# A change to a kernel

A Trainium2 kernel in raw Bass. Each change is traced through the code before it is run; then its result is given, and at the end why.

## The inputs

From the reference program:

~~~python
D_MODEL = 1024
BATCH = 1
SEQ = 256
DEPTH = 2
N_MIXERS = 4
RMS_EPS = 1e-6
LN_EPS = 1e-5
NEG_INF = -1e30
BIG = 1e9
D_FF = -(-8 * D_MODEL // (3 * 256)) * 256
CONV_WIDTH = 31
NSA_HEAD_DIM = 64
NSA_HEADS = D_MODEL // NSA_HEAD_DIM
NSA_KV_GROUPS = 4
NSA_CMP_BLOCK = 32
NSA_CMP_STRIDE = 16
NSA_SLC_BLOCK = 64
NSA_TOP_N = 16
NSA_LOCAL_BLOCKS = 2
NSA_WINDOW = 512
NSA_Q_CHUNK = 32
NSA_PROJ = NSA_HEADS * NSA_HEAD_DIM + 6 * NSA_KV_GROUPS * NSA_HEAD_DIM + 3 * NSA_HEADS
ROPE_THETA = 500000.0
ROPE_DIMS = NSA_HEAD_DIM // 4
S5_GROUP = 16
S5_STATE = 64
S5_N_GROUPS = D_MODEL // S5_GROUP
POOL_WINDOWS = (2, 4, 8, 16)
POOL_GROUP = D_MODEL // len(POOL_WINDOWS)
N_A_LAYERS = DEPTH // 2
N_B_LAYERS = DEPTH - N_A_LAYERS
N_META = 16
EPS = 1e-6
NEG_INF_2 = -1e30
D_FF_2 = 2816
GLA_HEADS = 4
GLA_DK = D_MODEL // 2 // GLA_HEADS
GLA_DV = D_MODEL // GLA_HEADS
GLA_QK = GLA_HEADS * GLA_DK
GLA_V = GLA_HEADS * GLA_DV
GLA_RANK = 16
GLA_TAU = 16.0
CHUNK = 64
N_Q_HEADS = 16
def setup_inputs(seed=0):
    out = dict(first_inputs(seed))
    for name, value in second_inputs(seed + 1).items():
        if name != "x":
            out[name + "_2"] = value
    return out
def setup_inputs(seed=0):
    import zlib
    import numpy as np
    out = dict(_drawn_inputs(seed))
    spreads = {}
    factors = {'nsa_q_gain': 8.0,
     'nsa_k_gain': 8.0,
     'nsa_cmp_pos': 6.304,
     'nsa_cmp_b1': 5.514,
     'gla_norm_2': 14.813,
     'kv_norm_2': 14.544,
     'swa_sinks_2': 48.154}
    for name, (base, spread) in spreads.items():
        noise = np.random.default_rng([zlib.crc32(name.encode()), seed]).standard_normal(out[name].shape)
        drawn = base * np.exp(spread * noise) if base else spread * noise
        out[name] = __import__('jax').numpy.asarray(drawn.astype(out[name].dtype))
    for name, factor in factors.items():
        out[name] = (out[name] * factor).astype(out[name].dtype)
    return out
~~~

## The kernel

This version passes the check below. Parts that the changes do not touch are left out, as marked.

~~~python
from contextlib import ExitStack
import numpy as np_
import concourse.bass as bass
from concourse import mybir
ALU = mybir.AluOpType
ACT = mybir.ActivationFunctionType
AX = mybir.AxisListType
F32 = mybir.dt.float32
F32R = mybir.dt.float32r
I32 = mybir.dt.int32
P = 128
D = 1024
KD = D // P
SEQ = 256
META = 16
L = SEQ + META
FF = 2816
KF = FF // P
KF_PARTS = -(-KF // KD)
RING = 4
# ... lines 21 to 37 left out
BASE, TILE, SIZE = {}, {}, {}
HALVES = TILES = 0
for _name, _n in STAGES:
    BASE[_name], TILE[_name], SIZE[_name] = HALVES, TILES, _n
# ... lines 42 to 57 left out
def last(name):
# ... lines 59 to 61 left out
        self.slot = b % RING
# ... lines 63 to 66 left out
        self.eng, self.sem, self.n, self.i, self.per, self.at = eng, sem, 0, None, 0, 0
# ... lines 68 to 80 left out
FFN_AFTER = {1: 0, 3: 1, 4: 2, 6: 3, 7: 4, 9: 5}
def build(nc, a, out, upto):
    with ExitStack() as ctx:
        def sb(name, shape, dt=F32):
            return ctx.enter_context(nc.sbuf_tensor(name, shape, dt))
        def sem(name):
            return ctx.enter_context(nc.semaphore(name))
        x = sb("x", [P, KD, L])
        xh, xl = sb("xh", [P, KD, L], F32R), sb("xl", [P, KD, L], F32R)
        sq = sb("sq", [P, KD, L])
        y = sb("y", [P, KD, L])
        sumsq, root, rx, ry = sb("sumsq", [P, L]), sb("root", [P, L]), sb("rx", [P, L]), sb("ry", [P, L])
        hh, hl = sb("hh", [P, KF, L], F32R), sb("hl", [P, KF, L], F32R)
        raw = sb("raw", [P, RING, KD * P])
# ... lines 95 to 111 stand in the diff
        m_hi, m_lo = sem("m_hi"), sem("m_lo")
        out_ok = sem("out_ok")
        dve_step, act_step, pool_step = sem("dve_step"), sem("act_step"), sem("pool_step")
# ... lines 115 to 117 left out
        def c0(u):
            return 0 if 4 <= u <= 7 else META
        def cg(u):
            return max(c0(u), c0(u + 1))
        def norm_of(u, post=False):
# ... lines 123 to 128 stand in the diff
        cv = scr[:, _o:_o + KD * SEQ].rearrange("p (k t) -> p k t", k=KD)
        _o += KD * SEQ
        cw = scr[:, _o:_o + 2 * SEQ].rearrange("p (k t) -> p k t", k=2)
        c_g, c_s, c_v, c_mu, c_d, c_sq, c_var, c_root, c_z, c_w, c_pad, c_tap = (
# ... lines 133 to 140 stand in the diff
            ins.then_inc(c_mu, 1)
            for j in range(KD):
                pe.wait_ge(c_sq, j + 1)
# ... lines 144 to 150 stand in the diff
                act.wait_ge(c_g, j + 1)
                if j >= 2:
                    act.wait_ge(c_v, j - 1)
                nc.scalar.activation(ts[:, j % 2, META:], tg[:, j % 2, META:], ACT.Sigmoid, bias=col("conv_bg", j)).then_inc(c_s, 1)
                ahead(b + 1)
            act.wait_ge(sum_ok, 1)
            for j in range(KD):
                act.wait_ge(c_d, j + 1)
                nc.scalar.activation(sq[:, j, META:], cv[:, j, :], ACT.Square).then_inc(c_sq, 1)
            act.wait_ge(c_var, 1)
            act.wait_ge(rms_ok, 1)
            nc.scalar.activation(root[:, META:], mix[1][:, 0:SEQ], ACT.Sqrt, bias=eps[:, 2:3]).then_inc(c_root, 1)
            for j in range(KD):
                act.wait_ge(c_z, j + 1)
                nc.scalar.activation(cv[:, j, :], cv[:, j, :], ACT.Silu, scale=col("ln_g", j), bias=col("ln_b", j)).then_inc(c_w, 1)
# ... lines 166 to 174 stand in the diff
                nc.vector.tensor_tensor(hl[:, j, META:], cv[:, j, :], hh[:, j, META:].bitcast(F32), ALU.subtract).then_inc(m_lo, 1)
            for j in range(KD):
                b = BASE["conv_in"] + 2 * j
                dve.wait_ge(used, b + 1)
                step(nc.vector.tensor_tensor(tu[:, j % 2, META:], bank("conv_in", 2 * j)[:, 0:SEQ], rx[:, META:], ALU.mult))
                ahead(b)
                dve.wait_ge(used, b + 2)
                nc.vector.tensor_tensor(tg[:, j % 2, META:], bank("conv_in", 2 * j + 1)[:, 0:SEQ], rx[:, META:], ALU.mult).then_inc(c_g, 1)
                dve.wait_ge(c_g, j + 1)
                dve.sem_inc(acc_used, 2)
# ... lines 185 to 304 left out
        def nsa_pool(pool, step):
# ... lines 306 to 311 left out
            for s in (0, 256):
                pool.affine_select(out=nmask[:, s:s + P], in_=nmask[:, s:s + P], compare_op=ALU.is_ge, fill=BIG, base=0,
                                   pattern=[[-1, P]], channel_multiplier=1).then_inc(n_mask, 1)
            for m, fill in ((ncm, BIG), (nc01, 0.0)):
                pool.affine_select(out=m, in_=m, compare_op=ALU.is_ge, fill=fill, base=-31,
# ... lines 317 to 323 stand in the diff
                if m >= 1:
                    pe.wait_ge(n_root, m if m < 6 else m - 3 if m >= 10 else 6)
                nc.tensor.matmul(mean_bank(m)[:, 0:SEQ], bones[:], nsq[:, m % 8, :], start=True, stop=True).then_inc(n_mean, 1)
            def perm(m):
                pe.wait_ge(n_n, m + 1)
                if m >= 2:
# ... lines 330 to 341 stand in the diff
            for m in range(6, 10):
                mean(m)
            pe.wait_ge(n_sig, 1)
            for qt in range(2):
                ins = nc.tensor.transpose(stat[:, P * qt:P * qt + P], tg[:, 1, META + P * qt:META + P * qt + P], ident[:])
# ... lines 347 to 448 left out
            pe.wait_ge(m_lo, 16)
# ... lines 450 to 456 stand in the diff
                    act.wait_ge(n_mean, m - 7)
                nc.scalar.activation(nsq[:, m % 8, :], src, ACT.Square).then_inc(n_sq, 1)
            def rooted(m):
                act.wait_ge(n_mean, m + 1)
                if m >= 2:
                    act.wait_ge(n_n, m - 1)
                s = 1.0 if m < 6 else 64.0
                nc.scalar.activation(nroot[:, m % 2, :], mean_bank(m)[:, 0:SEQ], ACT.Sqrt, scale=s,
                                     bias=eps[:, 0:1] if m < 6 else eps[:, 4:5]).then_inc(n_root, 1)
# ... lines 466 to 506 left out
            for n in range(4):
                h, t = divmod(n, 2)
                act.wait_ge(n_ct, n + 1)
                nc.scalar.activation(npct[:, h, t, :], stat[:, 0:SEQ], ACT.Copy).then_inc(n_cpt, 1)
            for n in range(len(UNITS)):
# ... lines 512 to 516 left out
                nc.scalar.activation(nPT[:, n % 2, :], (acc[3], stat)[n % 2][:, 0:384], ACT.Copy).then_inc(n_ptc, 1)
                if n % 4 == 0 and n:
# ... lines 519 to 533 stand in the diff
                if m:
# ... lines 535 to 538 left out
            def rotated(m):
# ... lines 540 to 545 left out
                nc.vector.tensor_tensor(v, v, nt, ALU.add).then_inc(n_k, 1)
# ... lines 547 to 551 left out
                    ins = nc.vector.tensor_tensor(nk[:, KTILES.index(m), :], bank("nsa_kv", m)[:, 0:SEQ], rx[:, META:], ALU.mult)
# ... lines 553 to 555 left out
                    ins = nc.vector.tensor_tensor(nv[:, VTILES.index(m), :], bank("nsa_kv", m)[:, 0:SEQ], rx[:, META:], ALU.mult)
# ... lines 557 to 570 left out
                nc.vector.scalar_tensor_tensor(nq[:, m, :], bank("nsa_q", m)[:, 0:SEQ], -1.0, rx[:, META:],
                                               ALU.mult, ALU.mult).then_inc(n_a, 1)
# ... lines 573 to 661 left out
        g_w, g_tri, g_lr, g_z, g_e, g_ln, g_ls, g_kr, g_b, g_bc, g_qr, g_dif, g_eq = (
            sem("g_" + s) for s in ("w", "tri", "lr", "z", "e", "ln", "ls", "kr", "b", "bc", "qr", "dif", "eq"))
        g_dec, g_v, g_vt, g_vc, g_kt, g_kc, g_r, g_rs, g_att, g_attc, g_kv, g_S, g_o, g_oc = (
            sem("g_" + s) for s in ("dec", "v", "vt", "vc", "kt", "kc", "r", "rs", "att", "attc", "kv", "S", "o", "oc"))
        g_sq, g_mean, g_root, g_f = (sem("g_" + s) for s in ("sq", "mean", "root", "f"))
        TOK = ((0, META), (META, P), (META + P, P))
        CHUNKS = [(0, META, 0, 0)] + [(META + 64 * n, 64, 1 + n // 2, 64 * (n % 2)) for n in range(4)]
        def gla_pool(pool, step):
# ... lines 670 to 673 left out
            step(pool.memset(gtri, 1.0))
# ... lines 675 to 688 stand in the diff
                for n, (s, w) in enumerate(TOK):
                    ins = nc.tensor.matmul((mix + [stat])[h][:, s:s + w], gls[0:w, n, P * h:P * h + P], gtri[0:w, 0:w], start=True, stop=True)
                ins.then_inc(g_b, 1)
            gemm("gla_q", xh, xl, 0, None)
            gemm("gla_v", xh, xl, 0, None)
# ... lines 694 to 712 left out
            def att(c):
                s, w, n, base = CHUNKS[c]
# ... lines 715 to 720 left out
            def kv(c):
                s, w, n, base = CHUNKS[c]
# ... lines 723 to 748 left out
            for h in range(4):
# ... lines 750 to 752 left out
                for v in range(2):
# ... lines 754 to 760 stand in the diff
                nc.scalar.activation(ge[0:w, n, :], mix[n][0:w, :], ACT.Abs).then_inc(g_e, 1)
            for m in range(2):
                ahead(BASE["gla_k"] + m)
            for n, (s, w) in enumerate(TOK):
                act.wait_ge(g_e, n + 1)
                nc.scalar.activation(ge[0:w, n, :], ge[0:w, n, :], ACT.Exp, scale=-1.0).then_inc(g_e, 1)
            act.wait_ge(g_e, 6)
            for n, (s, w) in enumerate(TOK):
                nc.scalar.activation(ge[0:w, n, :], ge[0:w, n, :], ACT.Ln, bias=1.0).then_inc(g_ln, 1)
# ... lines 770 to 803 left out
            for h in range(4):
                act.wait_ge(g_mean, h + 1)
                nc.scalar.activation(gsq[:, 2 * h, :], mix[h % 3][:, 0:L], ACT.Sqrt, scale=4.0, bias=eps[:, 0:1]).then_inc(g_root, 1)
            for m in range(KD):
# ... lines 808 to 817 stand in the diff
                src = bank(name, m)[:, 0:L]
                if scale is None:
                    ins = nc.vector.tensor_tensor(out_, src, rx[:], ALU.mult)
                else:
                    ins = nc.vector.scalar_tensor_tensor(out_, src, scale, rx[:], ALU.mult, ALU.mult)
                ins.then_inc(signal, 1)
                dve.wait_ge(signal, count)
                dve.sem_inc(acc_used, 1)
# ... lines 826 to 858 left out
            def masked(c):
                s, w, n, base = CHUNKS[c]
# ... lines 861 to 868 left out
            for c in range(5):
                if c + 1 < 5:
                    masked(c + 1)
                if c < 4:
# ... lines 873 to 875 left out
                    for h in range(4):
# ... lines 877 to 879 left out
                        else:
                            nc.vector.scalar_tensor_tensor(gS[:, h, :], gS[:, h, :], gdec[:, h, c:c + 1], src, ALU.mult, ALU.add).then_inc(g_S, 1)
                    dve.wait_ge(g_S, 4 * c + 4)
            dve.wait_ge(g_rs, 8)
            def low(m):
                dve.wait_ge(m_hi, 16 + m + 1)
                nc.vector.tensor_tensor(hl[:, m, :], y[:, m, :], hh[:, m, :].bitcast(F32), ALU.subtract).then_inc(m_lo, 1)
# ... lines 887 to 894 left out
                        low(m - 1)
# ... lines 896 to 902 stand in the diff
        svt = area(544).rearrange("p (m t) -> p m t", m=2)
# ... lines 904 to 913 left out
        kv_hi, kv_lo, s_kv, s_q, s_perm, s_k, s_tr, s_v, s_mask, s_nk = (
            sem("s_" + n) for n in ("kvhi", "kvlo", "kv", "q", "perm", "k", "tr", "v", "mask", "nk"))
        s_s, s_min, s_exp, s_es, s_p, s_pt, s_ptc, s_pmc, s_o = (
            sem("s_" + n) for n in ("s", "min", "exp", "es", "p", "pt", "ptc", "pmc", "o"))
        SUNITS = [(j, h) for j in range(KD) for h in range(2)]
        SQ = ((0, 144, 0), (144, 272, P))
        def swa_pool(pool, step):
            pool.wait_ge(m_lo, 24)
            step(pool.memset(smask, 0.0))
            for s in (META, 144 + META + P):
                v = smask[:, s:s + P]
# ... lines 925 to 932 stand in the diff
            dve.wait_ge(kv_hi, k + 1)
            nc.vector.scalar_tensor_tensor(hl[:, k, :], x[:, k, :], col("kv_norm", k), hh[:, k, :].bitcast(F32), ALU.mult, ALU.subtract).then_inc(kv_lo, 1)
        def kv_dve(dve, ahead):
            for m in range(4):
                b = BASE["kv"] + m
                dve.wait_ge(used, b + 1)
                nc.vector.tensor_tensor((sk, svt)[m // 2][:, m % 2, :], bank("kv", m)[:, 0:L], rx[:], ALU.mult).then_inc(s_kv, 1)
# ... lines 940 to 946 stand in the diff
                ins.then_inc(s_perm, 1)
            pe.wait_ge(root_ok, norm_of(8) + 1)
            for kt in range(2):
                for t in range(2):
                    nc.tensor.transpose(stat[:, 256 * kt + P * t:256 * kt + P * t + P], svt[:, t, META + P * kt:META + P * kt + P], ident[:])
# ... lines 952 to 954 left out
            def perm(m):
                pe.wait_ge(s_q, m + 1)
# ... lines 957 to 963 stand in the diff
            pe.wait_ge(acc_used, TILE["swa_q"] + 8)
# ... lines 965 to 999 left out
            for n in range(len(SUNITS) + 1):
# ... lines 1001 to 1003 left out
                    values(n - 1)
# ... lines 1005 to 1011 stand in the diff
            for m in range(KD):
                ahead(BASE["swa_q"] + m)
            def exps(n):
                j, h = SUNITS[n]
                head = 2 * j + h
                act.wait_ge(s_min, n + 1)
                if n >= 2:
                    act.wait_ge(s_pt, n - 1)
                b = 2 * (n % 2)
                for qt, (c, e, q) in enumerate(SQ):
                    nc.scalar.activation(sP[:, n % 2, c:c + e], sS[:, n % 2, c:c + e], ACT.Exp, scale=-1.0, bias=sstat[:, b + qt:b + qt + 1],
                                         accum_out=sstat[:, 8 + b + qt:9 + b + qt]).then_inc(s_exp, 1)
                nc.scalar.activation(sstat[:, 16 + b:18 + b], sstat[:, b:b + 2], ACT.Exp, bias=col("sinks", head)).then_inc(s_es, 1)
            exps(0)
            for n in range(len(SUNITS)):
                if n + 1 < len(SUNITS):
                    exps(n + 1)
                act.wait_ge(s_pt, n + 1)
                if n >= 2:
                    act.wait_ge(s_o, n - 1)
                nc.scalar.activation(sPT[:, n % 2, :], acc[2 + n % 2][:, 0:384], ACT.Copy).then_inc(s_ptc, 1)
                if n % 2 == 0 and n:
# ... lines 1034 to 1043 stand in the diff
                    dve.wait_ge(s_k, i)
                step(nc.vector.tensor_tensor(snt[:, 0:w], mix[1 + i % 2][:, 0:w], sinT[:, tab:], ALU.mult))
                step(nc.vector.tensor_tensor(v, v, cosT[:, tab:], ALU.mult))
                nc.vector.tensor_tensor(v, v, snt[:, 0:w], ALU.add).then_inc(s_k, 1)
# ... lines 1048 to 1050 left out
            for m in range(KD):
                b = BASE["swa_q"] + m
                dve.wait_ge(used, b + 1)
                nc.vector.scalar_tensor_tensor(sq_q[:, m, :], bank("swa_q", m)[:, 0:SEQ], -0.125, rx[:, META:], ALU.mult, ALU.mult).then_inc(s_q, 1)
                dve.wait_ge(s_q, m + 1)
                dve.sem_inc(acc_used, 1)
# ... lines 1057 to 1073 left out
            for n in range(len(SUNITS)):
# ... lines 1075 to 1090 left out
                    dve.wait_ge(s_o, n - 1)
                nc.vector.tensor_copy(sPM[0:META, n % 2, :], (stat, mix[2])[n % 2][0:META, 0:SEQ]).then_inc(s_pmc, 1)
# ... lines 1093 to 1099 stand in the diff
        def _(sp):
            for s in range(RING):
                sp.dma_start(raw[:, s, :], a["w"][s]).then_inc(raw_in[s], 16)
            with sp.Fori(1, HALVES // RING) as i:
                for s in range(RING):
                    sp.wait_ge(w_lo, RING * i - RING + s + 1)
                    sp.dma_start(raw[:, s, :], a["w"][bass.ds(RING * i + s, 1)].rearrange("a p n -> p (a n)")) \
                        .then_inc(raw_in[s], 16)
            for n in range(HALVES // RING * RING, HALVES):
# ... lines 1109 to 1130 stand in the diff
                        step(ins)
# ... lines 1132 to 1150 stand in the diff
                    pe.wait_ge(acc_used, q - 3)
                ks = range(part * KD, min(kt, part * KD + KD))
                for k in ks:
                    if wait:
                        pe.wait_ge(wait[0], wait[1] + k + 1)
                    w = slice((k % KD) * P, (k % KD + 1) * P)
                    for w_part, v_part in ((wh, hi), (wh, lo), (wl, hi)):
                        ins = nc.tensor.matmul(bank(name, t)[:, 0:L - c], w_part[:, h.slot, w], v_part[:, k, c:],
# ... lines 1159 to 1168 stand in the diff
                            b = BASE[name] + t * parts + part
                            q = TILE[name] + t + 4 * i
                            if isinstance(q, int) and q < 4:
# ... lines 1172 to 1208 stand in the diff
        def _(act):
            step = Chain(act, act_step)
            def split(h):
                act.wait_ge(raw_in[h.slot], 16 * h.round + 16)
                if not (isinstance(h.n, int) and h.n < RING):
                    act.wait_ge(used, h.n - RING + 1)
                nc.scalar.activation(wh[:, h.slot, :], raw[:, h.slot, :], ACT.Copy).then_inc(w_hi, 1)
            def ahead(b, i=0):
                if not isinstance(i, int) or b + RING * i + RING < HALVES:
# ... lines 1218 to 1224 stand in the diff
            def squares(src, v, k, c):
# ... lines 1226 to 1238 stand in the diff
                with act.Fori(0, KF // 2) as i:
                    for t in range(2):
                        n = KF * f + t + 2 * i + 1
                        act.wait_ge(f_g, n)
                        nc.scalar.activation(ts[:, t, c:], tg[:, t, c:], ACT.Silu).then_inc(f_s, 1)
# ... lines 1244 to 1274 stand in the diff
            for k in range(KD):
                x_parts(0, k)
            tables_act(act)
            for u in range(0, upto):
                rooted(norm_of(u), c0(u))
                if u == 7:
                    for m in range(4):
                        ahead(BASE["kv"] + m)
                f = FFN_AFTER.get(u)
# ... lines 1284 to 1290 stand in the diff
            def split(h):
                dve.wait_ge(w_hi, h.n + 1)
                nc.vector.tensor_tensor(wl[:, h.slot, :], raw[:, h.slot, :], wh[:, h.slot, :].bitcast(F32),
                                        ALU.subtract).then_inc(w_lo, 1)
            def ahead(b, i=0):
                if not isinstance(i, int) or b + RING * i + RING < HALVES:
                    split(Half(b + RING, i))
            def low_x(u, k):
                if u < upto:
                    c = c0(u)
                    dve.wait_ge(x_hi, 8 * u + k + 1)
                    nc.vector.scalar_tensor_tensor(xl[:, k, c:], x[:, k, c:], col(NEXT_GAIN[u], k),
                                                   xh[:, k, c:].bitcast(F32), ALU.mult, ALU.subtract).then_inc(x_lo, 1)
            def rms(v, c, dst):
                dve.wait_ge(root_ok, v + 1)
                nc.vector.reciprocal(dst[:, c:], root[:, c:]).then_inc(rms_ok, 1)
                dve.wait_ge(rms_ok, v + 1)
# ... lines 1308 to 1321 stand in the diff
                with dve.Fori(0, KF // 2) as i:
                    def low_h(t):
                        dve.wait_ge(f_hi, KF * f + t + 2 * i + 1)
                        nc.vector.tensor_tensor(hl[:, bass.ds(2 * i + t, 1), c:], th[:, t:t + 1, c:],
                                                hh[:, bass.ds(2 * i + t, 1), c:].bitcast(F32), ALU.subtract).then_inc(f_lo, 1)
                    for t in range(2):
                        n = KF * f + t + 2 * i + 1
                        b = BASE[name] + 2 * t
                        dve.wait_ge(used, Half(b, i).n + 1)
                        nc.vector.tensor_tensor(tg[:, t, c:], bank(name, 2 * t)[:, 0:L - c], rx[:, c:], ALU.mult).then_inc(f_g, 1)
                        dve.wait_ge(f_g, n)
                        if t == 1:
                            low_h(0)
                        ahead(b, i)
                        dve.wait_ge(used, Half(b + 1, i).n + 1)
                        step_u = nc.vector.tensor_tensor(tu[:, t, c:], bank(name, 2 * t + 1)[:, 0:L - c], rx[:, c:], ALU.mult)
                        step_u.then_inc(acc_used, 2)
                        ahead(b + 1, i)
                        dve.wait_ge(acc_used, TILE[name] + 4 * i + 2 * t + 2)
                        dve.wait_ge(f_s, n)
                        nc.vector.tensor_tensor(th[:, t, c:], tu[:, t, c:], ts[:, t, c:], ALU.mult).then_inc(f_h, 1)
                    low_h(1)
                name = f"ffn{f}_b"
                for m in range(KD):
                    for part in range(KF_PARTS):
                        b = BASE[name] + m * KF_PARTS + part
                        if part == KF_PARTS - 1:
# ... lines 1349 to 1369 stand in the diff
            for k in range(KD):
                low_x(0, k)
            tables_dve(dve, step)
            for u in range(0, upto):
                rms(norm_of(u), c0(u), rx)
                if u == 7:
                    kv_dve(dve, ahead)
                f = FFN_AFTER.get(u)
# ... lines 1378 to 1384 stand in the diff
    n = w.shape[1]
# ... lines 1386 to 1401 left out
def kernel(upto=10, **t):
# ... lines 1403 to 1412 left out
        "conv_in": _pairs(t["conv_w_in"][0]), "conv_out": _tiles(t["conv_w_out"][0]),
        "nsa_kv": _tiles(nsa[:, 1024:2560]), "nsa_gate": _tiles(nsa[:, 2560:]), "nsa_q": _tiles(nsa[:, hcols]),
        "nsa_out": _tiles(t["nsa_w_out"][0][hcols]),
        "gla_lr": _tiles(gla[:, 3072:]), "gla_k": _tiles(gla[:, 512:1024]), "gla_q": _tiles(gla[:, :512]),
        "gla_v": _tiles(gla[:, 1024:2048]), "gla_r": _tiles(gla[:, 2048:3072]), "gla_out": _tiles(t["gla_w_out_2"][0]),
        "kv": _tiles(t["w_kv_2"]), "swa_q": _tiles(t["swa_w_q_2"][0][:, hcols]), "swa_out": _tiles(t["swa_w_out_2"][0][hcols]),
# ... lines 1419 to 1460 left out
~~~

## The check

Each version is built for the chip and then run in the instruction-level simulator with its race detector on. The run must end, and the outputs must be finite and agree with the reference within bounds. A version can fail by a data race, a semaphore race, a deadlock, NaN or inf, wrong values, a read of memory that it has not written, or a refusal by the build. The simulator fills memory that was never written with NaN and refuses most reads of bytes that still belong to an earlier tile.

## Change 1, to the kernel above

~~~diff
--- before.py
+++ after.py
@@ -95,17 +95,18 @@
         wh, wl = sb("wh", [P, RING, KD * P], F32R), sb("wl", [P, RING, KD * P], F32R)
         par = sb("par", [P, NPAR])
         tg, ts, tu, th = (sb(n, [P, 2, L]) for n in ("tg", "ts", "tu", "th"))
-        ones = sb("ones", [P, P])
+        ones, ones4 = sb("ones", [P, P]), sb("ones4", [P, P])
         eps = sb("eps", [P, 5])
         scr = sb("scr", [P, SCRATCH])
         acc = [ctx.enter_context(nc.psum_tensor(f"acc{i}", [P, 512], F32)) for i in range(4)]
         stat = ctx.enter_context(nc.psum_tensor("stat", [P, 512], F32))
         mix = [ctx.enter_context(nc.psum_tensor(f"mix{i}", [P, 512], F32)) for i in range(3)]
         const_ok = sem("const_ok")
-        in_x, in_par, in_misc = sem("in_x"), sem("in_par"), sem("in_misc")
+        in_x, in_par = sem("in_x"), sem("in_par")
         raw_in = [sem(f"raw_in{i}") for i in range(RING)]
         w_hi, w_lo, used, acc_used = sem("w_hi"), sem("w_lo"), sem("used"), sem("acc_used")
-        x_new, x_hi, x_lo = sem("x_new"), sem("x_hi"), sem("x_lo")
+        x_new = [sem("x_even"), sem("x_odd")]
+        x_hi, x_lo = sem("x_hi"), sem("x_lo")
         sq_new, sum_ok, mean_ok, root_ok, rms_ok = (sem(n) for n in ("sq_new", "sum_ok", "mean_ok", "root_ok", "rms_ok"))
         y_new, t_new = sem("y_new"), sem("t_new")
         f_g, f_s, f_h, f_hi, f_lo = (sem(n) for n in ("f_g", "f_s", "f_h", "f_hi", "f_lo"))
@@ -123,6 +124,10 @@
             return u if u < 5 else 5 + 2 * (u - 5) + (not post)
         def bank(name, t):
             return acc[(TILE[name] + t) % 4]
+        def updated(u, k):
+            return 4 * (u - 1) + k // 2 + 1
+        def halved(v):
+            return v in [norm_of(u, True) for u in (5, 7, 8, 10)]
         mixers = {}
         cu = scr[:, 0:KD * (SEQ + CONV - 1)].rearrange("p (k t) -> p k t", k=KD)
         _o = KD * (SEQ + CONV - 1)
@@ -133,8 +138,9 @@
             sem(n) for n in ("c_g", "c_s", "c_v", "c_mu", "c_d", "c_sq", "c_var", "c_root", "c_z", "c_w", "c_pad", "c_tap"))
         def conv_pool(pool, step):
             pool.memset(cu[:, :, 0:CONV - 1], 0.0).then_inc(c_pad, 1)
-        def conv_pe(pe, gemm):
-            gemm("conv_in", xh, xl, META, (x_lo, 0))
+        def conv_pe(pe, gemm, begin):
+            begin(0, ("conv_in", 0), ("conv_in", 1))
+            gemm("conv_in", xh, xl, META, None, first=2)
             for j in range(KD):
                 pe.wait_ge(c_v, j + 1)
                 ins = nc.tensor.matmul(mix[0][:, 0:SEQ], ones[:], cv[:, j, :], start=(j == 0), stop=(j == KD - 1))
@@ -144,7 +150,7 @@
                 ins = nc.tensor.matmul(mix[1][:, 0:SEQ], ones[:], sq[:, j, META:], start=(j == 0), stop=(j == KD - 1))
             ins.then_inc(c_var, 1)
             gemm("conv_out", hh, hl, META, (m_lo, 0))
-        def conv_act(act, step, ahead, residual, post_norm):
+        def conv_act(act, step, ahead, residual):
             for j in range(KD):
                 b = BASE["conv_in"] + 2 * j
                 ahead(b)
@@ -166,9 +172,8 @@
                 act.wait_ge(c_w, j + 1)
                 nc.scalar.activation(hh[:, j, META:], cv[:, j, :], ACT.Copy).then_inc(m_hi, 1)
             for m in range(KD):
-                ahead(BASE["conv_out"] + m)
-                residual(1, m)
-        def conv_dve(dve, step, ahead, tail, post_norm):
+                residual(1, m, BASE["conv_out"] + m)
+        def conv_dve(dve, step, ahead, tail):
             taps = 0
             def low(j):
                 dve.wait_ge(m_hi, j + 1)
@@ -317,7 +322,7 @@
                                    pattern=[[P, 2], [-16, 16]], channel_multiplier=1).then_inc(n_mask, 1)
             pool.memset(nhk, 0.0).then_inc(n_mask, 1)
             pool.memset(nhv, 0.0).then_inc(n_mask, 1)
-        def nsa_pe(pe, gemm):
+        def nsa_pe(pe, gemm, begin):
             pe.wait_ge(shape_ok, 11)
             def mean(m):
                 pe.wait_ge(n_sq, m + 1)
@@ -330,12 +335,13 @@
                     pe.wait_ge(n_k, m - 1)
                 v = nk[:, m, :] if m < 6 else nq[:, m - 6, :]
                 nc.tensor.matmul(mix[1 + m % 2][:, 0:SEQ], rot[:], v, start=True, stop=True).then_inc(n_perm, 1)
-            gemm("nsa_kv", xh, xl, META, (x_lo, 16))
+            begin(2, ("nsa_kv", 0), ("nsa_kv", 1))
+            gemm("nsa_kv", xh, xl, META, None, first=2)
             gemm("nsa_gate", xh, xl, META, None)
             for m in range(KD):
                 if m < 6:
                     mean(m)
-                gemm("nsa_q", xh, xl, META, None, only=m)
+                gemm("nsa_q", xh, xl, META, None, first=m, last=m + 1)
                 if m < 6:
                     perm(m)
             pe.wait_ge(acc_used, TILE["nsa_q"] + 8)
@@ -450,7 +456,7 @@
             gemm("nsa_out", hh, hl, META, (m_lo, 8))
         def mean_bank(m):
             return mix[0] if m < 6 else acc[(m - 6) % 4]
-        def nsa_act(act, step, ahead, residual, post_norm):
+        def nsa_act(act, step, ahead, residual):
             def squared(m, src, more=None):
                 act.wait_ge(n_a, m + 1)
                 if m >= 8:
@@ -519,15 +525,14 @@
                     attn_hi(act, n // 4 - 1, n_o, n)
             attn_hi(act, KD - 1, n_o, len(UNITS))
             for m in range(KD):
-                ahead(BASE["nsa_out"] + m)
-                residual(3, m)
+                residual(3, m, BASE["nsa_out"] + m)
         def attn_hi(act, j, o, count, idx=1):
             act.wait_ge(o, count)
             nc.scalar.activation(hh[:, j, META:], mix[j % 2][:, 0:SEQ], ACT.Copy).then_inc(m_hi, 1)
         def attn_lo(dve, j, idx=1):
             dve.wait_ge(m_hi, 8 * idx + j + 1)
             nc.vector.tensor_tensor(hl[:, j, META:], mix[j % 2][:, 0:SEQ], hh[:, j, META:].bitcast(F32), ALU.subtract).then_inc(m_lo, 1)
-        def nsa_dve(dve, step, ahead, tail, post_norm):
+        def nsa_dve(dve, step, ahead, tail):
             def normed(m):
                 v = nk[:, m, :] if m < 6 else nq[:, m - 6, :]
                 dve.wait_ge(n_root, m + 1)
@@ -675,14 +680,14 @@
             step(pool.affine_select(out=gtri, in_=gtri, compare_op=ALU.is_ge, fill=0.0, base=0, pattern=[[1, P]], channel_multiplier=-1))
             pool.memset(gtri[0:64, 64:P], 0.0).then_inc(g_tri, 1)
             pool.memset(gatt.rearrange("p b h n -> p (b h n)"), 0.0).then_inc(g_tri, 1)
-        def gla_pe(pe, gemm):
-            gemm("gla_lr", xh, xl, 0, (x_lo, 40))
+        def gla_pe(pe, gemm, begin):
+            begin(5, ("gla_lr", 0), ("gla_k", 0))
             pe.wait_ge(g_w, 32)
             pe.wait_ge(g_lr, 2)
             for n, (s, w) in enumerate(TOK):
                 ins = nc.tensor.matmul(mix[n][0:w, :], ry[0:33, s:s + w], gwg[0:33, :], start=True, stop=True)
             ins.then_inc(g_z, 1)
-            gemm("gla_k", xh, xl, 0, None)
+            gemm("gla_k", xh, xl, 0, None, first=1)
             pe.wait_ge(g_ls, 3)
             pe.wait_ge(g_tri, 2)
             for h in range(4):
@@ -754,7 +759,7 @@
                     ins = nc.tensor.matmul(mix[h % 3][:, 0:L], ones[:], gsq[:, 2 * h + v, :], start=(v == 0), stop=(v == 1))
                 ins.then_inc(g_mean, 1)
             gemm("gla_out", hh, hl, 0, (m_lo, 16))
-        def gla_act(act, step, ahead, residual, post_norm):
+        def gla_act(act, step, ahead, residual):
             ahead(BASE["gla_lr"])
             act.wait_ge(g_z, 1)
             for n, (s, w) in enumerate(TOK):
@@ -808,10 +813,8 @@
                 act.wait_ge(g_f, m + 1)
                 nc.scalar.activation(hh[:, m, :], y[:, m, :], ACT.Copy).then_inc(m_hi, 1)
             for m in range(KD):
-                ahead(BASE["gla_out"] + m)
-                residual(6, m)
-            post_norm(6)
-        def gla_dve(dve, step, ahead, tail, post_norm):
+                residual(6, m, BASE["gla_out"] + m)
+        def gla_dve(dve, step, ahead, tail):
             def evac(name, m, out_, signal, count, scale=None):
                 b = BASE[name] + m
                 dve.wait_ge(used, b + 1)
@@ -896,7 +899,6 @@
             low(7)
             for m in range(KD):
                 tail(6, m, "gla_out", BASE["gla_out"] + m)
-            post_norm(6)
         mixers["pool"][5], mixers["pe"][5], mixers["act"][5], mixers["dve"][5] = gla_pool, gla_pe, gla_act, gla_dve
         at["o"] = 0
         sk = area(544).rearrange("p (m t) -> p m t", m=2)
@@ -925,8 +927,11 @@
                 pool.affine_select(out=v, in_=v, compare_op=ALU.is_ge, fill=BIG, base=0, pattern=[[-1, P]], channel_multiplier=1).then_inc(s_mask, 1)
             v = smask[:, 144 + META:144 + META + P]
             pool.affine_select(out=v, in_=v, compare_op=ALU.is_gt, fill=BIG, base=0, pattern=[[1, P]], channel_multiplier=-1).then_inc(s_mask, 1)
-        def kv_pe(pe, gemm):
-            gemm("kv", hh, hl, 0, (kv_lo, 0))
+        def kv_pe(pe, gemm, opening, mean):
+            opening((("kv", 0), ("kv", 1)), hh, hl, 0, (kv_lo, 0))
+            gemm("kv", hh, hl, 0, None, first=2, last=3)
+            mean(norm_of(7), c0(7))
+            gemm("kv", hh, hl, 0, None, first=3)
         def kv_act(act, k):
             nc.scalar.activation(hh[:, k, :], x[:, k, :], ACT.Copy, scale=col("kv_norm", k)).then_inc(kv_hi, 1)
         def kv_low(dve, k):
@@ -940,7 +945,8 @@
                 dve.wait_ge(s_kv, m + 1)
                 dve.sem_inc(acc_used, 1)
                 ahead(b)
-        def swa_pe(pe, gemm):
+        def swa_pe(pe, gemm, begin):
+            begin(8, ("swa_q", 0), ("swa_q", 1))
             pe.wait_ge(s_kv, 4)
             for m in range(2):
                 ins = nc.tensor.matmul(mix[1 + m][:, 0:L], rot[:], sk[:, m, :], start=True, stop=True)
@@ -957,7 +963,8 @@
                 pe.wait_ge(s_k, m + 1)
                 nc.tensor.matmul(mix[1 + m % 2][:, 0:SEQ], rot[:], sq_q[:, m, :], start=True, stop=True).then_inc(s_perm, 1)
             for m in range(KD):
-                gemm("swa_q", xh, xl, META, (x_lo, 64) if m == 0 else None, only=m)
+                if m >= 2:
+                    gemm("swa_q", xh, xl, META, None, first=m, last=m + 1)
                 if m:
                     perm(m - 1)
             perm(KD - 1)
@@ -1005,7 +1012,7 @@
                 if n < len(SUNITS):
                     turned(n)
             gemm("swa_out", hh, hl, META, (m_lo, 24))
-        def swa_act(act, step, ahead, residual, post_norm):
+        def swa_act(act, step, ahead, residual):
             act.wait_ge(s_tr, 1)
             nc.scalar.activation(sv[:, 0:2, :].rearrange("p a n -> p (a n)"), stat[:, :], ACT.Copy).then_inc(s_v, 1)
             nc.scalar.activation(sv[0:META, 2, :], mix[0][0:META, 0:256], ACT.Copy).then_inc(s_v, 1)
@@ -1034,10 +1041,8 @@
                     attn_hi(act, n // 2 - 1, s_o, n)
             attn_hi(act, KD - 1, s_o, len(SUNITS))
             for m in range(KD):
-                ahead(BASE["swa_out"] + m)
-                residual(9, m)
-            post_norm(9)
-        def swa_dve(dve, step, ahead, tail, post_norm):
+                residual(9, m, BASE["swa_out"] + m)
+        def swa_dve(dve, step, ahead, tail):
             def rotated(i, v, w, tab):
                 dve.wait_ge(s_perm, i + 1)
                 if i:
@@ -1093,7 +1098,6 @@
             attn_lo(dve, KD - 1, 3)
             for m in range(KD):
                 tail(9, m, "swa_out", BASE["swa_out"] + m)
-            post_norm(9)
         mixers["pool"][8], mixers["pe"][8], mixers["act"][8], mixers["dve"][8] = swa_pool, swa_pe, swa_act, swa_dve
         block = ctx.enter_context(nc.Block())
         @block.sync
@@ -1109,22 +1113,26 @@
                 sp.wait_ge(w_lo, n - RING + 1)
                 sp.dma_start(raw[:, n % RING, :], a["w"][n]).then_inc(raw_in[n % RING], 16)
             for k in range(KD):
-                sp.wait_ge(x_new, 8 * upto + k + 9)
+                sp.wait_ge(x_new[k % 2], updated(upto, k))
                 sp.dma_start(out[k], x[:, k, META:]).then_inc(out_ok, 16)
             sp.wait_ge(out_ok, 16 * KD)
         @block.gpsimd
         def _(pool):
             step = Chain(pool, pool_step)
             pool.memset(ones[:], 1.0 / D).then_inc(const_ok, 1)
+            pool.memset(ones4[:], 4.0 / D).then_inc(const_ok, 1)
             for n, v in enumerate((1e-6, 4e-6, 1e-5, HALF_PI, 64e-6)):
                 pool.memset(eps[:, n:n + 1], v).then_inc(const_ok, 1)
             tables_pool(pool, step)
-            def norm_sum(v, c):
+            def norm_sum(v, c, between=()):
+                between = dict(between)
                 pool.wait_ge(sq_new, 8 * v + 2)
                 if v:
                     pool.wait_ge(mean_ok, v)
                 step(pool.tensor_tensor(sumsq[:, c:], sq[:, 0, c:], sq[:, 1, c:], ALU.add))
                 for k in range(2, KD):
+                    if k in between:
+                        between[k]()
                     pool.wait_ge(sq_new, 8 * v + k + 1)
                     ins = pool.tensor_tensor(sumsq[:, c:], sumsq[:, c:], sq[:, k, c:], ALU.add)
                     if k < KD - 1:
@@ -1132,19 +1140,28 @@
                 ins.then_inc(sum_ok, 1)
             def post_update(u):
                 norm_sum(norm_of(u, True), c0(u))
-                for k in range(KD):
+                def add(k):
                     pool.wait_ge(t_new, 8 * (u - 5) + k + 1)
-                    pool.tensor_tensor(x[:, k, c0(u):], x[:, k, c0(u):], y[:, k, c0(u):], ALU.add).then_inc(x_new, 1)
+                    pool.tensor_tensor(x[:, k, c0(u):], x[:, k, c0(u):], y[:, k, c0(u):], ALU.add).then_inc(x_new[0], 1)
+                add(0)
+                add(2)
+                if u < upto and u != 7:
+                    norm_sum(norm_of(u), c0(u), ((2, lambda: add(4)), (3, lambda: add(6))))
+                else:
+                    add(4)
+                    add(6)
+                    if u < upto:
+                        norm_sum(norm_of(u), c0(u))
             for u in range(0, upto + 1):
                 if u in mixers.get("pool", {}):
                     mixers["pool"][u](pool, step)
                 if u >= 5:
                     post_update(u)
-                if u < upto:
+                elif u < upto:
                     norm_sum(norm_of(u), c0(u))
         @block.tensor
         def _(pe):
-            pe.wait_ge(const_ok, 6)
+            pe.wait_ge(const_ok, 7)
             def half(h, q, name, t, part, hi, lo, c, kt, wait):
                 pe.wait_ge(w_lo, h.n + 1)
                 if part == 0 and q is not None:
@@ -1159,10 +1176,10 @@
                                                start=(k == 0 and w_part is wh and v_part is hi),
                                                stop=(k == kt - 1 and w_part is wl))
                 ins.then_inc(used, 1)
-            def gemm(name, hi, lo, c, wait, kt=KD, only=None):
+            def gemm(name, hi, lo, c, wait, kt=KD, first=0, last=None):
                 parts = -(-kt // KD)
+                last = SIZE[name] // parts if last is None else last
                 body = 4 * parts
-                rounds = SIZE[name] // body
                 def tiles(i, ts):
                     for t in ts:
                         for part in range(parts):
@@ -1172,37 +1189,52 @@
                                 q = None
                             half(Half(b, i * parts), q, name, t, part, hi, lo, c, kt,
                                  wait if t == 0 else None)
-                if only is not None:
-                    tiles(0, [only])
-                    return
+                peel = min(4, last) if first else 0
+                tiles(0, range(first, peel))
+                first = max(first, peel)
+                rounds = (last - first) // 4
                 if rounds > 1:
-                    if TILE[name] < 4:
-                        tiles(0, range(4))
-                        with pe.Fori(1, rounds) as i:
-                            tiles(i, range(4))
-                    else:
-                        with pe.Fori(0, rounds) as i:
-                            tiles(i, range(4))
-                elif rounds:
-                    tiles(0, range(4))
-                tiles(0, range(4 * rounds, SIZE[name] // parts))
+                    with pe.Fori(first // 4, first // 4 + rounds) as i:
+                        tiles(i, range(4))
+                    first += 4 * rounds
+                tiles(0, range(first, last))
+            def opening(pair, hi, lo, c, wait):
+                for name, t in pair:
+                    pe.wait_ge(w_lo, BASE[name] + t + 1)
+                    if TILE[name] + t >= 4:
+                        pe.wait_ge(acc_used, TILE[name] + t - 3)
+                for k in range(KD):
+                    pe.wait_ge(wait[0], wait[1] + k + 1)
+                    w = slice(k * P, (k + 1) * P)
+                    for name, t in pair:
+                        slot = (BASE[name] + t) % RING
+                        for w_part, v_part in ((wh, hi), (wh, lo), (wl, hi)):
+                            ins = nc.tensor.matmul(bank(name, t)[:, 0:L - c], w_part[:, slot, w], v_part[:, k, c:],
+                                                   start=(k == 0 and w_part is wh and v_part is hi),
+                                                   stop=(k == KD - 1 and w_part is wl))
+                        if k == KD - 1:
+                            ins.then_inc(used, 1)
             def mean(v, c):
                 pe.wait_ge(sum_ok, v + 1)
                 if v:
                     pe.wait_ge(root_ok, v)
-                nc.tensor.matmul(stat[:, 0:L - c], ones[:], sumsq[:, c:], start=True, stop=True).then_inc(mean_ok, 1)
-            def ffn(f, u):
-                gemm(f"ffn{f}_a", xh, xl, cg(u), (x_lo, 8 * u), KD)
-                gemm(f"ffn{f}_b", hh, hl, cg(u), (f_lo, KF * f), KF)
+                nc.tensor.matmul(stat[:, 0:L - c], (ones4 if halved(v) else ones)[:], sumsq[:, c:], start=True,
+                                 stop=True).then_inc(mean_ok, 1)
+            def begin(u, *pair):
+                opening(pair, xh, xl, cg(u), (x_lo, 8 * u))
+                mean(norm_of(u), c0(u))
             for u in range(0, upto):
-                mean(norm_of(u), c0(u))
+                f = FFN_AFTER.get(u)
                 if u == 7:
-                    kv_pe(pe, gemm)
-                f = FFN_AFTER.get(u)
+                    kv_pe(pe, gemm, opening, mean)
+                    gemm("ffn4_a", xh, xl, cg(u), (x_lo, 8 * u))
+                elif f is not None:
+                    begin(u, (f"ffn{f}_a", 0), (f"ffn{f}_a", 1))
+                    gemm(f"ffn{f}_a", xh, xl, cg(u), None, first=2)
+                else:
+                    mixers["pe"][u](pe, gemm, begin)
                 if f is not None:
-                    ffn(f, u)
-                else:
-                    mixers["pe"][u](pe, gemm)
+                    gemm(f"ffn{f}_b", hh, hl, cg(u), (f_lo, KF * f), KF)
                 if u + 1 >= 5:
                     mean(norm_of(u + 1, True), c0(u + 1))
         @block.scalar
@@ -1218,7 +1250,10 @@
                     split(Half(b + RING, i))
             def x_parts(u, k):
                 c = c0(u)
-                act.wait_ge(x_new, 8 * u + 8 + k + 1 if u else 16)
+                if u:
+                    act.wait_ge(x_new[k % 2], updated(u, k))
+                else:
+                    act.wait_ge(in_x, 16)
                 if u < upto:
                     nc.scalar.activation(xh[:, k, c:], x[:, k, c:], ACT.Copy, scale=col(NEXT_GAIN[u], k)).then_inc(x_hi, 1)
                     squares(x, norm_of(u), k, c)
@@ -1226,13 +1261,6 @@
                 if v:
                     act.wait_ge(sum_ok, v)
                 nc.scalar.activation(sq[:, k, c:], src[:, k, c:], ACT.Square).then_inc(sq_new, 1)
-            def rooted(v, c, post=False):
-                act.wait_ge(mean_ok, v + 1)
-                if v:
-                    act.wait_ge(rms_ok, v)
-                s = 4.0 if post else 1.0
-                nc.scalar.activation(root[:, c:], stat[:, 0:L - c], ACT.Sqrt, scale=s,
-                                     bias=eps[:, 1:2] if post else eps[:, 0:1]).then_inc(root_ok, 1)
             def ffn(f, u):
                 base = BASE[f"ffn{f}_a"]
                 c = cg(u)
@@ -1244,31 +1272,41 @@
                         ahead(base + 2 * t, i)
                         ahead(base + 2 * t + 1, i)
                         act.wait_ge(f_h, n)
-                        act.wait_ge(const_ok, 6)
+                        act.wait_ge(const_ok, 7)
                         nc.scalar.activation(hh[:, bass.ds(2 * i + t, 1), c:], th[:, t:t + 1, c:], ACT.Copy).then_inc(f_hi, 1)
                 base = BASE[f"ffn{f}_b"]
                 for m in range(KD):
-                    for part in range(KF_PARTS):
+                    for part in range(KF_PARTS - 1):
                         ahead(base + m * KF_PARTS + part)
-                    residual(u + 1, m)
-                if u + 1 >= 5:
-                    post_norm(u + 1)
-            def residual(u, m):
+                    residual(u + 1, m, base + m * KF_PARTS + KF_PARTS - 1)
+            def rooted(v, c):
+                act.wait_ge(mean_ok, v + 1)
+                if v:
+                    act.wait_ge(rms_ok, v)
+                nc.scalar.activation(root[:, c:], stat[:, 0:L - c], ACT.Sqrt,
+                                     bias=eps[:, 1:2] if halved(v) else eps[:, 0:1]).then_inc(root_ok, 1)
+            def residual(u, m, b):
+                if m < KD - 1:
+                    ahead(b)
                 if u < 5:
                     x_parts(u, m)
                 else:
                     act.wait_ge(y_new, 8 * (u - 5) + m + 1)
                     squares(y, norm_of(u, True), m, c0(u))
-            def post_norm(u):
-                rooted(norm_of(u, True), c0(u), post=u not in (6, 9))
-                for k in range(KD):
+                if m == KD - 1:
+                    if u >= 5:
+                        rooted(norm_of(u, True), c0(u))
                     if u == 7 and u < upto:
-                        act.wait_ge(x_new, 8 * u + 8 + k + 1)
-                        kv_act(act, k)
-                    x_parts(u, k)
+                        for k in range(KD):
+                            act.wait_ge(x_new[k % 2], updated(u, k))
+                            kv_act(act, k)
+                    if u >= 5:
+                        for k in range(KD):
+                            x_parts(u, k)
+                    ahead(b)
             act.dma_start(par[:], a["par"]).then_inc(in_par, 16)
-            act.dma_start(x[:], a["x"]).then_inc(x_new, 16)
-            act.wait_ge(const_ok, 6)
+            act.dma_start(x[:], a["x"]).then_inc(in_x, 16)
+            act.wait_ge(const_ok, 7)
             for s in range(RING):
                 split(Half(s))
             act.wait_ge(in_par, 16)
@@ -1284,7 +1322,7 @@
                 if f is not None:
                     ffn(f, u)
                 else:
-                    mixers["act"][u](act, step, ahead, residual, post_norm)
+                    mixers["act"][u](act, step, ahead, residual)
         @block.vector
         def _(dve):
             step = Chain(dve, dve_step)
@@ -1308,14 +1346,29 @@
             def post_norm(u):
                 c = c0(u)
                 rms(norm_of(u, True), c, ry)
-                for k in range(KD):
-                    dve.wait_ge(y_new, 8 * (u - 5) + k + 1)
+                def scaled(k):
                     nc.vector.scalar_tensor_tensor(y[:, k, c:], y[:, k, c:], col(POST_GAIN[u], k), ry[:, c:],
                                                    ALU.mult, ALU.mult).then_inc(t_new, 1)
+                def add(k):
+                    if k % 2:
+                        dve.wait_ge(t_new, 8 * (u - 5) + k + 1)
+                        nc.vector.tensor_tensor(x[:, k, c:], x[:, k, c:], y[:, k, c:], ALU.add).then_inc(x_new[1], 1)
+                for k in range(4):
+                    scaled(k)
+                    if k:
+                        add(k - 1)
+                add(3)
                 for k in range(KD):
                     if u == 7 and u < upto:
                         kv_low(dve, k)
-                    low_x(u, k)
+                    else:
+                        low_x(u, k)
+                    if k + 4 < KD:
+                        scaled(k + 4)
+                        add(k + 4)
+                if u == 7 and u < upto:
+                    for k in range(KD):
+                        low_x(u, k)
             def ffn(f, u):
                 name = f"ffn{f}_a"
                 c = cg(u)
@@ -1349,21 +1402,24 @@
                             tail(u + 1, m, name, b)
                         else:
                             ahead(b)
-                if u + 1 >= 5:
-                    post_norm(u + 1)
             def tail(u, m, name, b):
                 dve.wait_ge(used, b + 1)
                 c = c0(u)
                 if u < 5:
-                    nc.vector.tensor_tensor(x[:, m, META:], x[:, m, META:], bank(name, m)[:, 0:SEQ], ALU.add).then_inc(x_new, 1)
-                    dve.wait_ge(x_new, 8 * u + 8 + m + 1)
+                    nc.vector.tensor_tensor(x[:, m, META:], x[:, m, META:], bank(name, m)[:, 0:SEQ], ALU.add).then_inc(x_new[m % 2], 1)
+                    dve.wait_ge(x_new[m % 2], updated(u, m))
                 else:
                     nc.vector.tensor_copy(y[:, m, c:], bank(name, m)[:, 0:L - c]).then_inc(y_new, 1)
                     dve.wait_ge(y_new, 8 * (u - 5) + m + 1)
                 dve.sem_inc(acc_used, 1)
-                ahead(b)
+                if m < KD - 1:
+                    ahead(b)
                 if u < 5:
                     low_x(u, m)
+                if m == KD - 1:
+                    if u >= 5:
+                        post_norm(u)
+                    ahead(b)
             for s in range(RING):
                 split(Half(s))
             dve.wait_ge(in_par, 16)
@@ -1378,7 +1434,7 @@
                 if f is not None:
                     ffn(f, u)
                 else:
-                    mixers["dve"][u](dve, step, ahead, tail, post_norm)
+                    mixers["dve"][u](dve, step, ahead, tail)
 def _tiles(w):
     import numpy as np
     w = np.asarray(w)
~~~

### Trace

1. Hunks in order.
- Allocations: `ones4` [P,P] is new, `in_misc` is dropped, and `x_new` becomes a list `x_even`/`x_odd`.
- Helpers `updated(u, k)` and `halved(v)` are new.
- conv, nsa, gla and swa PE: the first two tiles go through `begin`, the rest through `gemm(..., first=)`. ACT and DVE mixers lose `post_norm`, and the last `ahead` moves.
- `kv_pe`: opening of tiles 0 and 1, tile 2, mean, tile 3.
- sync: the output wait uses the parity list.
- Pool: `const_ok` reaches 7, `norm_sum` gets `between`, and `post_update` adds only even k.
- PE: `gemm` has new range logic, plus `opening`, `mean` with `ones4`, and `begin`.
- ACT: x arrives on `in_x`, `rooted` loses its scale, `residual` absorbs post norm.
- DVE: `post_norm` adds odd k and interleaves; `tail` calls it before the last `ahead`.

2. Constants. Pool increments `const_ok` 1 + 1 + 5 = 7 times, matching `pe.wait_ge(const_ok, 7)` and the ACT waits. `ones4` is written by the second memset, so 7 covers it. It grows SBUF by 512 B per partition; SCRATCH is not printed, so no total can be formed. One semaphore goes and one comes.

3. Scale. The old post norm took sqrt(4·mean + 4e-6) except at u = 6 and 9. `halved` lists `norm_of(u, True)` for 5, 7, 8, 10, giving 5, 9, 11, 15. Plain norms with u ≥ 5 are even (6, 8, ... 14), and u < 5 gives 0 to 4, so no plain norm is caught. With 4/D in the matmul and `eps[:, 1:2]`, the value is the same.

4. Counts of `x_new`. For u = 1..4, DVE increments each parity four times per stage: u=1, k=0 → 1; u=1, k=7 → 4; u=4, k=7 → 16. At u=5, k=0 the wait is 17. From there Pool supplies parity 0 and DVE parity 1. Can different increments meet one wait? Pool's first add waits `t_new`, which DVE raises only after all of its u = 4 updates were waited for, so values above 16 on parity 0 come only from Pool. At the output, `updated(10, 7)` = 40, equal to 4·10. The x load now signals `in_x`, which ACT waits for at 16; DVE reads x only behind `x_hi`.

5. `gemm` ranges.
- conv_in, 16 tiles, first=2: peel 4 runs tiles 2 and 3; rounds = 3; `Fori(1, 4)` runs 4..15. Its first `acc_used` wait is 4 − 3 = 1, legal for TILE 0.
- nsa_kv, 12 tiles: 2, 3, then i = 1, 2.
- - ffn_a with first=2, 44 tiles: 2, 3, then i = 1..10.
- ffn_b, 24 halves in 3 parts: last = 8, `Fori(0, 2)`, half offset 4·3·i.
- nsa_q with first=m, last=m+1: m=0 gives peel 0 and runs tile 0; m=2 gives peel 3 and runs tile 2; m=4 has an empty peel, then range(4, 5); m=7 runs 7.
- gla_k, first=1: 1, 2, 3. kv: tile 2 (peel 3), then tile 3.
None is skipped or doubled.

6. `opening`. Tiles t and t+1 sit in different banks of `acc`, so the second `start` cannot clear the first bank's written bits. Each bank sees `start` at k=0 and `stop` at k=7 with `wl`. `used` rises at k=7 for the first tile, then the second, and PE completes matmuls in program order. `gla_lr` 0 and `gla_k` 0 are consecutive tiles and halves in the consumers' count. `acc_used ≥ TILE+t−3` is the wait `half` used. `cg(u)` gives META for 0, 2, 8 and 0 for 5, the old c values; `8 * u` gives 0, 16, 40, 64, the old x_lo bases.

7. Does moving the last `ahead(b)` starve PE? With b = base−1 it splits half base+3. `begin` waits only for halves base and base+1, split by `ahead` of base−4 and base−3. So opening and mean run before base+3 exists. For kv, tile 2 needs base+2 (from base−2), and tile 3 comes after the mean. ACT issues `ahead(b)` after its `x_parts`, before `rooted(norm_of(u))`; DVE issues it before `rms`. None of the work ahead of it needs base+3. No cycle.

8. Interleave at u=5. DVE: scaled 0..3 with adds 1 and 3, then low_x 0, scaled 4, low_x 1, scaled 5, add 5, low_x 2, scaled 6, and so on. Pool: add 0, add 2, then `sq_new ≥ 8v+2`, which needs x 0 and x 1. ACT gets x 0 from Pool and x 1 from DVE add 1, which waits only `t_new`. Pool's add 4 waits `t_new` 5, i.e. scaled 4, behind `x_hi` for k=0: available. add 6 waits scaled 6, behind `x_hi` for k=2, from add 2: available. ACT k=3 takes DVE add 3. Squares 4..7 follow adds 4..7. At u=7 Pool does all adds before `norm_sum`; scaled 4 waits only for kv_low 0, whose `kv_act` needs add 0. At the end kv_act 7 needs add 7, after kv_low 3. At u=10 `low_x` is empty, and Pool finishes adds 4 and 6.

9. Data hazards. `scaled` lost its `y_new` wait; `tail` waits `y_new` for each m, the last before `post_norm`. ACT's squares of y are finished before `scaled` overwrites y: `rms` waits `root_ok`, behind the mean, behind `sum_ok`. DVE's odd add waits `t_new`; `low_x` of an odd k reads x after `x_hi`, which ACT raises after `x_new[1]`. Pool and DVE touch disjoint k of x and y. Could a later `tail` overwrite y while Pool's add 6 reads it? `low_x(u, 6)` waits `x_hi`, after `x_new[0]`; that closes it, and `kv_low` does likewise at u=7.

10. `sumsq`, `sq`, `root`, `stat`. Pool's overwrite of `sumsq` waits `mean_ok ≥ v`. ACT's squares wait `sum_ok ≥ v`. `rooted` waits `rms_ok ≥ v`, and the mean waits `root_ok ≥ v` before rewriting `stat`. The mean now follows the opening, but swa's transposes into `stat` still come after `root_ok ≥ norm_of(8)+1`, and gla's use waits `g_ls`, which DVE raises after its `rms`. At kv, hh is rewritten by ffn4 only through `f_h`, from tiles that PE issues after kv tile 3.

11. Unseen: any left-out use of `x_new`, `in_misc` or an `ry` writer in `gla_pool`; no printed line shows one. The scratch total is also unseen.

12. Weighing. No fault is met. The riskiest new access is Pool's interleaved even-k add into x while DVE and ACT work on neighbouring k; `pool.wait_ge(t_new, 8 * (u - 5) + k + 1)` and ACT's `x_new[k % 2]` wait close it. The forecast is that the run ends and values agree.

Verdict before the run: it passes the check (chance of passing: 85 in 100).

### Result

The version passed the check.

## Why change 1 passed

A near version deadlocked:

~~~text
DeadlockException: Deadlock detected!
simulate(): machine quiescent with 64 timeline(s) still parked — deadlock:
  core 0 I-12573: parked on SemWait { wait: SyncWait { sync_type: semaphore, id: 213, ant_name: Some("s_kvhi"), wait_mode: sem_ge_imm, wait_value: Some(5), wait_reg: None }, receive_overhead_ns: 7 }
  core 0 I-13479: parked on SemWait { wait: SyncWait { sync_type: semaphore, id: 108, ant_name: Some("w_lo"), wait_mode: sem_ge_reg, wait_value: None, wait_reg: Some("SP_tmp_71") }, receive_overhead_ns: 0 }
[cut]
~~~

From that version to this one:

~~~diff
--- before.py
+++ after.py
@@ -1146,9 +1146,11 @@
                 add(0)
                 add(2)
-                if u < upto:
+                if u < upto and u != 7:
                     norm_sum(norm_of(u), c0(u), ((2, lambda: add(4)), (3, lambda: add(6))))
                 else:
                     add(4)
                     add(6)
+                    if u < upto:
+                        norm_sum(norm_of(u), c0(u))
             for u in range(0, upto + 1):
                 if u in mixers.get("pool", {}):
~~~

The riskiest place is Pool's sum for `norm_of(7)` at u = 7. There ACT runs all eight `kv_act` calls, each behind `act.wait_ge(x_new[k % 2], updated(u, k))`, before the first `x_parts(u, k)` produces a square of x. So the first `sq_new` for that norm needs all eight x updates, even ones from Pool included. The passing code has `if u < upto and u != 7`: Pool runs `add(4)` and `add(6)` first and only then calls `norm_sum`.

In the near version u = 7 took the interleaved branch. After `add(0)` and `add(2)`, Pool waits in `norm_sum` for `sq_new` at 8v + 2, ahead of `add(4)`. ACT completes `kv_act` 0 to 3 and waits for x 4, so no square comes. DVE's `kv_low` for k = 4 waits for `kv_hi` at 5. The message prints exactly that: `s_kvhi`, `wait_value: Some(5)`. The printed SP wait on `w_lo` is likely a consequence, since DVE issues no further splits. Pool's and ACT's own waits are in the cut part.

The rule comes from the code: two queues must not each place the other's needed increment behind their own wait. At the other post-norm stages, `x_parts` 0 and 1 need only Pool's `add(0)` and DVE's `add(1)`, so interleaving is safe.

On a chip. No chip run of this version is shown, and a pass in the simulator leaves that open.

The trace in hindsight. The forecast was right. Step 8 decided it: it follows u = 7 separately and finds that Pool makes all even adds before `norm_sum`. It does not say that the squares come only after all eight `kv_act` calls, which is why the exception is needed.

One clause of step 9 is false: "Pool and DVE touch disjoint k of x and y". Only the adds are disjoint; `scaled(k)` on DVE writes y for all eight k, and Pool's even reads are ordered by `t_new`.

Step 10 rests partly on left-out lines for `g_ls`. The pass settles step 11's doubts about leftover names and space, for this build and the simulator.

To carry over. When one engine's updates are interleaved into a reduction that waits on another engine, check at each stage whether that other engine needs the later updates before its first increment. A stage with an extra pass over all tiles, as `kv_act` at u = 7, needs its own check.
